# A change to a kernel

A Trainium2 kernel in raw Bass. Each change is traced through the code before it is run; then its result is given, and at the end why.

## The inputs

From the reference program:

~~~python
D_MODEL = 1024
BATCH = 1
SEQ = 512
DEPTH = 2
DEC_BATCH = 8
DEC_SEQ = 8
PAST_LEN = 512
PAGE_SIZE = 128
N_MIXERS = 2
N_NSA_LAYERS = (DEPTH + 1) // 2
N_GDN_LAYERS = DEPTH // 2
NSA_HEAD_DIM = 64
NSA_HEADS = D_MODEL // NSA_HEAD_DIM
NSA_KV_GROUPS = 4
NSA_Q_WIDTH = NSA_HEADS * NSA_HEAD_DIM
NSA_KV_WIDTH = NSA_KV_GROUPS * NSA_HEAD_DIM
NSA_N_KV = 6
NSA_CACHED = 4
NSA_IN = NSA_Q_WIDTH + NSA_N_KV * NSA_KV_WIDTH + 3 * NSA_HEADS
CMP_BLOCK = 32
CMP_STRIDE = 16
SEL_BLOCK = 64
SEL_TOP_N = 8
WINDOW = 512
NSA_Q_BLOCK = 64
FORCE_BONUS = 1e4
REL_BUCKETS = 32
REL_MAX_DIST = 128
GDN_HEAD_K = 128
GDN_HEAD_V = 128
GDN_QK_HEADS = D_MODEL // GDN_HEAD_K
GDN_V_HEADS = 2 * GDN_QK_HEADS
GDN_QK_W = GDN_QK_HEADS * GDN_HEAD_K
GDN_V_W = GDN_V_HEADS * GDN_HEAD_V
GDN_CONV = 4
GDN_CONV_CH = 2 * GDN_QK_W + GDN_V_W
GDN_IN = GDN_CONV_CH + GDN_V_W + 2 * GDN_V_HEADS
GDN_CHUNK = 64
FFN_HIDDEN = 4 * D_MODEL
RMS_EPS = 1e-6
NEG_INF = -1e30
~~~

The reference program's inputs, by name, type and shape:

~~~text
x_prompt: float32 [1, 512, 1024]
x_sample: float32 [8, 8, 1024]
cache_kv: float32 [1, 40, 128, 4, 4, 64]
cache_win: float32 [1, 8, 512, 2, 4, 64]
state_ssm: float32 [1, 8, 16, 128, 128]
state_conv: float32 [1, 8, 3, 4096]
page_table: int32 [8, 4]
rel_bias: float32 [32, 16]
norm_mix: float32 [2, 1024]
norm_ffn: float32 [2, 1024]
norm_final: float32 [1024]
nsa_w_in: float32 [1, 1024, 2608]
nsa_w_out: float32 [1, 1024, 1024]
nsa_cmp_w1: float32 [1, 2, 32, 64, 64]
nsa_cmp_w2: float32 [1, 2, 64, 64]
nsa_cmp_pe: float32 [1, 2, 32, 64]
gdn_w_in: float32 [1, 1024, 6176]
gdn_conv_w: float32 [1, 4, 4096]
gdn_a_log: float32 [1, 16]
gdn_dt_bias: float32 [1, 16]
gdn_norm_w: float32 [1, 128]
gdn_w_out: float32 [1, 2048, 1024]
ffn_w1: float32 [2, 1024, 4096]
ffn_w2: float32 [2, 4096, 1024]
~~~

## The kernel

This version passes the check below. Parts that the changes do not touch are left out, as marked.

~~~python
from contextlib import ExitStack
import numpy as np
import concourse.bass as bass
from concourse import mybir
F32 = mybir.dt.float32
I32 = mybir.dt.int32
ALU = mybir.AluOpType
ACT = mybir.ActivationFunctionType
AX = mybir.AxisListType.X
D = 1024
KD = D // 128
TP = 512
NSEQ, TD = 8, 8
TS = NSEQ * TD
T = TP + TS
PT = TP // 128
H, G, DH = 16, 4, 64
# ... lines 18 to 20 left out
CB, CST = 32, 16
# ... lines 22 to 27 left out
GH, GV = 8, 16
# ... lines 29 to 34 left out
def constants():
# ... lines 36 to 41 left out
    same = (i // 8 == j // 8)
    c["odd_of"], c["even_of"] = (i == (j | 1)), (i == j - j % 2)
# ... lines 44 to 51 stand in the diff
    out["lower_c"], out["upper_c"] = (i >= j).astype(np.float32), (i <= j).astype(np.float32)
    out["ident_c"] = (i == j).astype(np.float32)
# ... lines 54 to 87 left out
def release_semaphores(S, keep=()):
# ... lines 89 to 91 left out
    S.nc.all_engine_barrier(sem_only=True)
    S.held = kept
def keep_busy(S, times, bank, at=0):
    n = (512 - at) // 32
    for _ in range(times):
# ... lines 97 to 114 left out
        self.S, self.kslots = S, kslots
# ... lines 116 to 121 left out
def dense_prefetch(sp, S, nxt, prev=None):
# ... lines 123 to 144 left out
        per = 2 * d.body_groups()
# ... lines 146 to 152 left out
def dense_products(pe, S, d, moving, between=None):
# ... lines 154 to 156 left out
    def group(it, g):
        for ks in range(d.kslots):
# ... lines 159 to 161 left out
            if isinstance(it, int):
                pe.wait_ge(d.loaded[slot], 16 * (it * uses + v // SLOTS + 1))
            else:
                pe.wait_ge(d.loaded[slot], it * (16 * uses) + 16 * (v // SLOTS + 1))
            for m in range(2):
                pair = 2 * (g % 2) + m
                if ks == 0:
                    pe.wait_ge(d.bank_free, it * (2 * gb) + 2 * g + m + 1)
                for k in range(KD):
                    w = S.ring[:, slot, k * 256 + m * 128:k * 256 + m * 128 + 128]
                    x = moving(ks * KD + k)
                    first, last = ks == 0 and k == 0, ks == d.kslots - 1 and k == KD - 1
# ... lines 174 to 180 left out
        for it in range(iters):
# ... lines 182 to 204 left out
def dense_chunks(eng, S, d, emit, after=None, ready=None):
# ... lines 206 to 212 left out
    def body(it, groups):
        for g in range(groups):
            for m in range(2):
                eng.wait_ge(made, it * (2 * gb) + 2 * g + m + 1 + base)
# ... lines 217 to 236 left out
def norm_scalar(act, S, n, arrived=None):
# ... lines 238 to 250 left out
def norm_vector(dve, S, n, between=None):
# ... lines 252 to 271 left out
        S.pages_in = S.sem("pages_in")
# ... lines 273 to 297 left out
    rows = S.rows_dram[0:1, :]
# ... lines 299 to 303 left out
    near, rows = S.near_dram[0:1, :], S.rows_dram[0:1, :]
# ... lines 305 to 352 left out
    high = KD // 2
# ... lines 354 to 375 left out
def nsa_in_stage(S):
    nc = S.nc
    NS = NSEQ + 1
    STR = PAST // CST
    PP = NPG * NS
    HALF = CB // 4
    d = S.dense["nsa_in"]
    sem = S.sem
# ... lines 384 to 397 left out
        w2 = sb("cmp_w2", [128, 2, 128])
# ... lines 399 to 428 left out
        w1 = S.ring[:, 2:4].rearrange("p s (o i c) -> p s o i c", o=2, i=HALF)
# ... lines 430 to 432 left out
        columns = lambda u: NS * STR + (8 if u in (0, 2) else 0)
# ... lines 434 to 842 left out
        sem = S.sem
# ... lines 844 to 847 left out
        turned, turned_out, pv = sem("pa_turned"), sem("pa_turned_out"), sem("pa_pv")
        cmp_read, cstep, cexp, cready = sem("pa_cmp_read"), sem("pa_cstep"), sem("pa_cexp"), sem("pa_cready")
        cpv, o_done, o_out = sem("pa_cpv"), sem("pa_o_done"), sem("pa_o_out")
        S.keys_in, S.rows_in, S.blocks_in = ([sem(f"da_{k}_in{b}") for b in range(KV_BUFFERS)] for k in ("keys", "rows", "blocks"))
        vec, win_set, q_set, newb_set, news_set = sem("da_vec"), sem("da_win_set"), sem("da_q_set"), sem("da_newb_set"), sem("da_news_set")
# ... lines 853 to 872 left out
        slot, at = {}, 0
        for job in range(NJ):
# ... lines 875 to 881 left out
        chunk_no, at = {}, 0
# ... lines 883 to 896 left out
        def blocks_of(g):
            return [(0, i) for i in range(PT)] if g == 0 else (
                [(1, i) for i in range(1, PT)] if g == 1 else [(2, 2), (2, 3), (3, 3)])
# ... lines 900 to 1491 left out
        self.kind, self.part, self.index, self.units = kind, part, index, units
class Ended:
    def __init__(self, product, c11, c22, c21, c12, u3_set, blocks=4):
        self.product, self.blocks = product, blocks
# ... lines 1496 to 1507 left out
    blocks, u = [], 0
    for part in range(2):
# ... lines 1510 to 1520 left out
        sums = x_sum[:].rearrange("p a b t -> p (a b t)").rearrange("p (k t) -> p k t", t=T)
        self.sq = [sums[:, k] for k in range(6)] + [prod[:, 0, k] for k in range(2)]
        self.diag = prod[:, 1].rearrange("p a t -> p (a t)")[:, 0:640].rearrange("p (c t) -> p c t", c=5)
        self.columns = lambda kind: S.rstd[:, 1, 5 * kind:5 * kind + 5]
        flat = S.ps[:].rearrange("p b c -> p (b c)")
        self.sum = lambda c: flat[:, 384 * c:384 * c + 1]
        self.sums = flat[:, 0:1920].rearrange("p (c t) -> p c t", c=5)[:, :, 0]
        self.rows = S.pairs[:, 1]
        sem = lambda name: S.sem(f"final_{name}")
# ... lines 1530 to 1550 left out
    a_ = S.nc.scalar
# ... lines 1552 to 1577 left out
        mm = total(c)
# ... lines 1579 to 1623 left out
    sem = lambda name: S.sem(f"mlp{layer}_{name}")
    blocks = mlp_blocks()
# ... lines 1626 to 1898 left out
def add_seven_stage(S, name, pairs, q, nxt, room=None, back=None, block=None):
    nc = S.nc
    d = S.dense[name]
    sem = lambda k: S.sem(f"{name}_{k}")
    per = pairs // 4
    blocks = [range(per * i, per * i + per) for i in range(4)]
# ... lines 1905 to 1909 left out
        sums = [first_sums[:, 0], first_sums[:, 1], last_sum[:]]
# ... lines 1911 to 2052 left out
def gdn_in_stage(S):
# ... lines 2054 to 2056 left out
    sem = lambda name: S.sem(f"gi_{name}")
    NB = 16
    NT = PT + 1
# ... lines 2060 to 2065 left out
    with ExitStack() as ctx:
# ... lines 2067 to 2078 left out
        w0, w1 = sb("w0", [128, NT, GV]), sb("w1", [128, NT, GV])
# ... lines 2080 to 2095 left out
        gate_mm, gate_row, turned, gate, lut, cumsum_mm, zeroed = (
            sem(k) for k in ("gate_mm", "gate_row", "turned", "gate", "lut", "cumsum_mm", "zeroed"))
# ... lines 2098 to 2271 left out
        def _(act):
# ... lines 2273 to 2277 left out
            def first_tap(n, m):
# ... lines 2279 to 2285 left out
                a_.activation(cv[:, m, 0:CV], pre[:, 2 * (n % 2) + m, 0:CV], ACT.Copy,
                              scale=convw[:, 4 * h:4 * h + 1]).then_inc(tap0, 1)
# ... lines 2288 to 2313 left out
            for n in range(NB + 4):
                base = 4 * (n % 2)
                if n == 1:
                    act.wait_ge(mean_mm, 1)
                    for half in range(2):
                        a_.activation(root_tile[:, half * HT:half * HT + HT], S.ps[:, base + 1 + 2 * half, 0:HT], ACT.Sqrt,
                                      scale=1.0 / D, bias=S.eps[:]).then_inc(root, 1)
# ... lines 2321 to 2350 left out
                if n == 3:
                    act.wait_ge(gate, 5)
                    a_.activation(w1[:], w1[:], ACT.Exp).then_inc(lut, 1)
                    a_.activation(params[:, 0, :], params[:, 0, :], ACT.Exp).then_inc(lut, 1)
                if n == 4:
                    act.wait_ge(gate, 6)
                    a_.activation(w1[:], w1[:], ACT.Ln).then_inc(lut, 1)
# ... lines 2358 to 2365 left out
                if n < NB:
# ... lines 2367 to 2369 left out
                    a_.activation(prod[:, 0, 0:HT], S.ps[:, base, 0:HT], ACT.Copy).then_inc(c11, 1)
# ... lines 2371 to 2377 left out
        def _(pool):
# ... lines 2379 to 2391 left out
            def normalise(n):
                at = 2 * (n % 2)
# ... lines 2394 to 2416 left out
            def keep_last(n):
# ... lines 2418 to 2420 left out
                if n == NB - 1:
                    pool.wait_ge(last_normal, 2)
                    g.tensor_copy(S.conv_tail[:, :, 0:3], p[:, :, TP:TP + 3]).then_inc(last_set, 1)
                    g.tensor_copy(S.conv_tail[:, :, 3:].rearrange("p c (n t) -> p c n t", t=3),
                                  p[:, :, 3 + TP:].rearrange("p c (n t) -> p c n t", t=TD + 3)[:, :, :, TD:]).then_inc(last_set, 1)
                    return
                g.tensor_copy(last3[:, h:h + 2, :], p[:, :, TP:TP + 3]).then_inc(last_set, 1)
                g.tensor_copy(hist[:, h:h + 2, :].rearrange("p c (n t) -> p c n t", t=3),
                              p[:, :, 3 + TP:].rearrange("p c (n t) -> p c n t", t=TD + 3)[:, :, :, TD:]).then_inc(last_set, 1)
# ... lines 2430 to 2442 left out
        def _(dve):
# ... lines 2444 to 2498 left out
            for n in range(NB + 4):
# ... lines 2500 to 2511 left out
                if n == TURN + 1:
                    dve.wait_ge(turned, 1)
# ... lines 2514 to 2568 left out
                    dve.wait_ge(u2_set, n + 1)
                    v.tensor_tensor(prod[:, 0, HT:T], u2[:], c, ALU.add).then_inc(c12, 1)
            dve.wait_ge(unit, 16 - LATE)
# ... lines 2572 to 2578 stand in the diff
SHARED = 3 * 4 * HT
def late_root(S, e):
    return {12: S.state[:], 13: S.rstd[:, 0], 14: S.root2[:], 15: S.shared[:, 0:T]}[e]
# ... lines 2582 to 2586 left out
    def __init__(self, S, name, steps):
        self.order = {e: {step: i + 1 for i, step in enumerate(names)} for e, names in steps.items()}
        self.sem = {e: S.sem(f"{name}_{e}") for e in steps}
# ... lines 2590 to 2603 stand in the diff
def wait_step(eng, c, e, job, step=None):
# ... lines 2605 to 2612 stand in the diff
    return flat(t, rows)[:, rows * j:rows * j + rows]
def halves(a):
# ... lines 2615 to 2617 left out
def gdn_stage(S):
    nc = S.nc
    zd, out_d = S.dense["gdn_z"], S.dense["gdn_out"]
    with ExitStack() as ctx:
        sb = lambda name, shape: ctx.enter_context(nc.sbuf_tensor(name, shape, F32))
        sem = S.sem
        state = S.state[:, 0:512].rearrange("p (j v) -> p j v", j=4)
        zs = S.shared[:, 0:ZM_AT].rearrange("p (c t) -> p c t", c=4)
        small = S.shared[:, SMALL_AT:SMALL_AT + 24].rearrange("p (b k j) -> p b k j", b=2, k=3)
        names = ("a", "t", "tt", "u", "qk", "qdec", "kb", "vb", "kdec")
        tiles = sb("gdn_tiles", [128, 2, len(names), 4, 128])
# ... lines 2629 to 2637 stand in the diff
        C = [Counted(S, f"gdn_tile{p}", tile_steps(LEVELS)) for p in range(2)]
        Q = Counted(S, "gdn_seq", tile_steps(SEQ_LEVELS))
# ... lines 2640 to 2646 stand in the diff
        zm_zero, zm_k, zm_q, zm_used = sem("gdn_zm_zero"), sem("gdn_zm_k"), sem("gdn_zm_q"), sem("gdn_zm_used")
        seq_decayed, ue_set, ue_used, seq_mm, seq_add = (
            sem(f"gdn_{x}") for x in ("seq_decayed", "ue_set", "ue_used", "seq_mm", "seq_add"))
        block = ctx.enter_context(nc.Block(no_gpsimd_drain=True))
        rows_of = lambda c: TS if c is Q else 128
        blocks_of = lambda c: 1 if c is Q else 2
# ... lines 2653 to 2670 left out
        def _(sp):
            for hg in range(4):
# ... lines 2673 to 2675 left out
                wait_step(sp, C[1], "vec", hg * 2 + 1, "state3")
                sp.dma_start(S.out["state"][hg], state[:]).then_inc(state_out, 16)
# ... lines 2678 to 2690 left out
        def _(pool):
            g = nc.gpsimd
            def g_rows(c, b, i, job, hg, pr):
                rows = rows_of(c)
                prev, pj = before(b, hg, pr)
                wait_step(pool, prev, "pe", pj, "value" if prev is Q else "kcum")
                mask = S.c("incl_seq" if c is Q else "incl")[0:rows, 0:rows].unsqueeze(1).broadcast_to([rows, 4, rows])
                done(g.tensor_tensor(flat(buf[b]["t"], rows).rearrange("p (j t) -> p j t", j=4), mask,
                                     S.gdec[0:rows, i, 4 * hg:4 * hg + 4].unsqueeze(2).broadcast_to([rows, 4, rows]),
# ... lines 2700 to 2707 stand in the diff
                wait_step(pool, c, "pool", job, "pair_i")
            def first_inverse(c, b, job, name, mask):
# ... lines 2710 to 2716 stand in the diff
                w = wide[b]["qdec"][:, 0:4 * rows].rearrange("p (a e t) -> p a e t", a=2, e=2)
                wait_step(pool, c, "vec", job, "qk0")
                wait_step(pool, c, "act", job, "upto")
                done(g.tensor_tensor(w, w, qkv[:, 0:2, 128 * i:128 * i + rows].unsqueeze(2).broadcast_to([128, 2, 2, rows]),
                                     ALU.mult), c, "pool")
            def query_key(c, b, job):
                rows = rows_of(c)
                w = flat(buf[b]["qk"], rows).rearrange("p (j t) -> p j t", j=4)
# ... lines 2725 to 2730 stand in the diff
                    pool.wait_ge(z_out, 4 * hg + c + 1)
                    o = S.gq[:, 8 * hg + 4 + c]
# ... lines 2733 to 2751 left out
            for hg in range(4):
# ... lines 2753 to 2772 left out
                wait_step(pool, Q, "pe", hg, "value")
# ... lines 2774 to 2779 left out
        def _(pe):
            ident = S.c("ident")
            def tile_products(c, b, i, job, hg, pr, qkv):
                rows = rows_of(c)
                tok = slice(128 * i, 128 * i + rows)
                bank = lambda k: S.ps[0:rows, 4 * b + k, :]
# ... lines 2786 to 2797 left out
                if pr:
                    wait_step(pe, prev, "vec", pj, "state3")
# ... lines 2800 to 2806 left out
            def tile_front(c, b, i, job, hg, pr, qkv):
                rows, blocks = rows_of(c), blocks_of(c)
# ... lines 2809 to 2820 stand in the diff
                    pe.wait_ge(z_out, 4 * hg)
                done(nc.tensor.matmul(bank(3)[:, 0:w], after[0:rows, 0:rows], flat(B["t"], rows), start=True, stop=True), c, "pe")
                wait_step(pe, c, "act", job, "vb")
                done(nc.tensor.matmul(S.ps[:, 4 * b, 0:w], S.ones[0:rows, :], flat(B["t"], rows), start=True, stop=True), c, "pe")
                yield
                wait_step(pe, c, "act", job, "decay")
# ... lines 2827 to 2830 left out
                levels = levels_of(c)
                for n, lv in enumerate(levels):
                    if n == 0:
                        wait_step(pe, c, "act", job, "upto")
                        wait_step(pe, c, "vec", job, "a3")
                        wait_step(pe, c, "pool", job, "t")
# ... lines 2837 to 2887 stand in the diff
                B = buf[b]
                bank = lambda k: S.ps[:, 4 * b + k, :]
                col = lambda j: slice(128 * j, 128 * j + 128)
# ... lines 2891 to 2893 left out
                for j in range(4):
                    mm = nc.tensor.matmul(bank(0)[:, col(j)], inverse[:, b, j, :], B["vb"][:, j, :], start=j == 0, stop=i == 0,
                                          skip_group_check=True)
                if i:
                    yield
                    wait_step(pe, c, "act", job, "kcum")
                    wait_step(pe, C[1 - b], "vec", job if b else job - 1, "state3")
                    for j in range(4):
                        mm = nc.tensor.matmul(bank(0)[:, col(j)], B["a"][:, j, :], state[:, j, :], start=False, stop=True,
                                              skip_group_check=True)
                    done(mm, c, "pe")
                    wait_step(pe, c, "pool", job, "qdec")
                    for j in range(4):
                        mm = nc.tensor.matmul(bank(1)[:, col(j)], B["qdec"][:, j, :], state[:, j, :], start=j == 0,
                                              stop=False, skip_group_check=True)
                    done(mm, c, "pe")
                else:
                    done(mm, c, "pe")
                    wait_step(pe, c, "pe", job, "value")
# ... lines 2913 to 2917 left out
                    mm = nc.tensor.matmul(bank(2)[:, col(j)], B["kdec"][:, j, :], B["u"][:, j, :], start=True, stop=True)
                done(mm, c, "pe")
                wait_step(pe, c, "pool", job, "qk")
                for j in range(4):
                    mm = nc.tensor.matmul(bank(1)[:, col(j)], B["qk"][:, j, :], B["u"][:, j, :], start=i == 0, stop=True,
                                          skip_group_check=True)
# ... lines 2924 to 2930 left out
                    mm = nc.tensor.transpose(S.ps[:, 4 * b + 1, w * j:w * j + w], buf[b]["kb"][r, j, :], ident[r, r])
# ... lines 2932 to 2960 left out
            for hg in range(4):
# ... lines 2962 to 2966 left out
                for pr in range(2):
# ... lines 2968 to 2973 left out
                    first, second = [tile_back(c, b, i, job, norms_before(hg, pr)) for c, b, i, job in jobs(hg, pr)]
# ... lines 2975 to 2987 left out
                B = buf[0]
                wait_step(pe, N[0], "act", 2 * hg + 1, "out")
                pe.wait_ge(seq_in, hg * 16 + 16)
                for j in range(4):
                    cols = slice(128 * j, 128 * j + 128)
                    pe.wait_ge(zm_k, hg * 4 + j + 1)
                    pe.wait_ge(zm_q, hg * 4 + j + 1)
                    for n in range(4):
                        for part in range(2):
                            for s in (n, n + 4):
                                r = 64 * part + 32 * (s // 4)
# ... lines 2999 to 3006 stand in the diff
                wait_step(pe, Q, "pool", hg, "qk")
                for j in range(4):
                    mm = nc.tensor.matmul(S.ps[TS:128, 1, 128 * j:128 * j + 128], head(B["qk"], j, TS), B["u"][0:TS, j, :],
                                          start=False, stop=True, skip_group_check=True)
# ... lines 3011 to 3018 left out
                        mm = nc.tensor.matmul(S.ps[:, 2 * h, :], B["kdec"][r, j, :],
                                              ue[j % 2][r].rearrange("p n v -> p (n v)"), start=True, stop=True)
# ... lines 3021 to 3024 left out
                pe.sem_inc(Q.sem["pe"], 1)
# ... lines 3026 to 3034 left out
        def _(act):
            a_ = nc.scalar
            def tile_front(c, b, i, job, hg, pr):
                rows = rows_of(c)
                B, w = buf[b], 4 * rows
                prev, pj = before(b, hg, pr)
                wait_step(act, c, "pe", job, "vturn")
                wait_step(act, prev, "pe", pj, "value")
                if b and pr == 0:
                    wait_step(act, Q, "pe", hg)
# ... lines 3045 to 3052 left out
            def scaled_keys(c, b, i, job, hg, pr, name, factor):
                rows = rows_of(c)
                wait_step(act, c, "pe", job, "turned")
# ... lines 3056 to 3059 left out
                else:
                    wait_step(act, c, "pool", job, "tt")
                    if pr == 0:
                        wait_step(act, Q, "pe", hg)
                for j in range(4):
                    k = a_.activation(buf[b][name][0:rows, j, :], S.ps[0:rows, 4 * b + 3, 256 + 128 * (j // 2):384 + 128 * (j // 2)],
                                      ACT.Copy, scale=factor[0:rows, i, 4 * hg + j:4 * hg + j + 1])
# ... lines 3067 to 3078 stand in the diff
                yield
            def square(n, c, b, nj):
                r = slice(TS, 128) if n is NQ else slice(0, 128)
# ... lines 3082 to 3087 left out
            def out(n, b, nj, hg, pr):
# ... lines 3089 to 3091 left out
                done(a_.activation(S.gq[:, 8 * h + 4:8 * h + 8, 128 * i:128 * i + w],
                                   S.ps[:, 4 * b + 1, 0:4 * w].rearrange("p (j t) -> p j t", j=4), ACT.Copy,
                                   scale=S.gnormw[:, 0:1]), n, "act")
# ... lines 3095 to 3104 left out
            for hg in range(4):
                for pr in range(3):
# ... lines 3107 to 3115 left out
                    for c, b, i, job in jobs(hg, pr):
                        scaled_keys(c, b, i, job, hg, pr, "kdec", S.rest)
                    for n, _, b, nj in tail:
                        out(n, b, nj, hg, pr)
                    for c, b, i, job in jobs(hg, pr):
# ... lines 3121 to 3127 stand in the diff
                act.wait_ge(zm_zero, 1)
                for j in range(4):
                    act.wait_ge(zm_used, hg * 4 + j + 1)
                    z = a_.activation(bass.AP(S.shared, ZM_AT + 512 * (j % 2), [[SHARED, 128], [128, 2], [32 + TD, 4], [1, TD]]),
                                      S.ps[:, 3, TS * j:TS * j + TS].rearrange("p (a n t) -> p a n t", a=2, t=TD), ACT.Copy, scale=-1.0)
                    z.then_inc(zm_k, 1)
                act.wait_ge(zm_k, hg * 4 + 4)
                act.sem_inc(Q.sem["act"], 1)
                if hg == 3:
                    square(NQ, Q, 0, 3)
# ... lines 3138 to 3143 left out
        def _(dve):
            v = nc.vector
            def pair_weights(c, b, i, job, hg, pr):
                rows = rows_of(c)
# ... lines 3148 to 3159 stand in the diff
                prev, pj = before(b, hg, pr)
                wait_step(dve, c, "act", job, "decay")
                wait_step(dve, c, "pe", job, "kk")
                wait_step(dve, prev, "pe", pj, "value")
# ... lines 3164 to 3167 left out
            def query_key(c, b, job, hg, pr):
# ... lines 3169 to 3173 left out
                if pr == 0:
                    wait_step(dve, Q, "pe", hg)
                qk = S.ps[0:rows, 4 * b + 2, 2 * rows:4 * rows].rearrange("p (a t) -> p a t", a=2).unsqueeze(2).broadcast_to([rows, 2, 2, rows])
                done(v.tensor_tensor(pairs(flat(B_(b, "qk"), rows)), qk, pairs(flat(B_(b, "u"), rows)), ALU.mult), c, "vec")
            B_ = lambda b, k: buf[b][k]
# ... lines 3179 to 3204 stand in the diff
                v.reciprocal(tile, tile).then_inc(late_inverse, 1)
                dve.wait_ge(late_inverse, [*LATE_AT.values()].index(e) + 1)
# ... lines 3207 to 3211 left out
                done(v.tensor_reduce(small[r, b, 0, :], buf[b]["kb"][r], AX, ALU.add), n, "vec")
                yield
                wait_step(dve, n, "vec", nj, "square_sum")
                done(v.tensor_scalar(small[r, b, 1, :], small[r, b, 0, :], 1.0 / 128, EPS, ALU.mult, ALU.add), n, "vec")
# ... lines 3216 to 3220 left out
                done(v.tensor_tensor(buf[b]["kb"][r], S.ps[r, 4 * b + 1, :].rearrange("p (j v) -> p j v", j=4),
                                     small[r, b, 2, :].unsqueeze(2).broadcast_to([r.stop - r.start, 4, 128]), ALU.mult), n, "vec")
                yield
            def tile_back(c, b, i, job, hg):
                bank = lambda k: S.ps[:, 4 * b + k, :].rearrange("p (j v) -> p j v", j=4)
                wait_step(dve, c, "pe", job, "value")
                done(v.tensor_tensor(buf[b]["u"][:], bank(0), S.beta[:, i, 4 * hg:4 * hg + 4].unsqueeze(2).broadcast_to([128, 4, 128]),
                                     ALU.mult), c, "vec")
                wait_step(dve, c, "pe", job, "state_read")
                wait_step(dve, c, "pe", job, "state")
# ... lines 3231 to 3234 left out
                for j in range(4):
                    if i == 0:
                        done(v.tensor_copy(state[:, j, :], bank(2)[:, j, :]), c, "vec")
# ... lines 3238 to 3244 stand in the diff
                for pr in range(3):
                    tail = [norm_sum(n, b, nj) for n, _, b, nj in norms_before(hg, pr)]
# ... lines 3247 to 3268 left out
                B = buf[0]
                dve.wait_ge(zm_zero, 1)
                wait_step(dve, Q, "pool", hg, "qdec")
                qd = wide[0]["qdec"]
                for j in range(4):
                    dve.wait_ge(zm_used, hg * 4 + j + 1)
                    v.tensor_copy(bass.AP(S.shared, ZM_AT + 512 * (j % 2) + 256, [[SHARED, 128], [128, 2], [32 + TD, 4], [1, TD]]),
                                  qd[:, TS * j:TS * j + TS].rearrange("p (a n t) -> p a n t", a=2, t=TD)).then_inc(zm_q, 1)
                wait_step(dve, Q, "pe", hg, "value")
                done(v.tensor_tensor(B["u"][0:TS], S.ps[0:TS, 1, :].rearrange("p (j v) -> p j v", j=4),
                                     S.beta[0:TS, PT, 4 * hg:4 * hg + 4].unsqueeze(2).broadcast_to([TS, 4, 128]), ALU.mult), Q, "vec")
                wait_step(dve, Q, "vec", hg, "u")
                def by_sequence(j):
                    dve.wait_ge(ue_used, hg * 4 + j + 1)
                    v.tensor_tensor(ue[j % 2], B["u"][0:TS, j:j + 1, :].broadcast_to([TS, 4, 128]),
                                    S.c("seq_in_half")[0:TS, :].unsqueeze(2).broadcast_to([TS, 4, 128]), ALU.mult).then_inc(ue_set, 1)
# ... lines 3285 to 3290 left out
                for j in range(4):
# ... lines 3292 to 3294 left out
                    for h in range(2):
                        dve.wait_ge(seq_mm, hg * 8 + 2 * j + h + 1)
                        part = seq_state[:, j, 4 * h:4 * h + 4, :]
# ... lines 3298 to 3305 left out
def build(nc, dram, out):
    S = Tiles()
    S.nc, S.dram, S.out = nc, dram, out
    with ExitStack() as ctx:
        S.held = []
        S.sem = lambda name: new_semaphore(S, name)
        sb = lambda name, shape, dt=F32: ctx.enter_context(nc.sbuf_tensor(name, shape, dt))
        S.ps = ctx.enter_context(nc.psum_tensor("ps", [128, 8, 512], F32))
        S.pairs = S.ps[:].rearrange("p (a b) c -> p a b c", b=2)[:, :, :, 0:HT]
        S.x = sb("x", [128, KD, T])
        S.xn = sb("xn", [128, KD, T])
        S.ring = sb("ring", [128, SLOTS, 8 * 256])
        S.rstd = sb("rstd", [128, 2, T])
        S.ones = sb("ones", [128, 128])
        S.eps = sb("eps", [128, 1])
        S.cst = sb("cst", [128, dram["cst"].shape[1]])
        S.c = lambda name: S.cst[:, CCOL[name][0]:CCOL[name][1]]
        S.normw = sb("normw", [128, 5 * KD])
        S.near_dram = nc.dram_tensor("near_scratch", [H * 128, NEAR], F32)
        S.rows_dram = nc.dram_tensor("rows_scratch", [H * TD, ROW + 1], F32)
        S.gate_dram = nc.dram_tensor("gate_scratch", [TS, 3 * H], F32)
        S.x_dram = nc.dram_tensor("x_scratch", [128, KD * T], F32)
        S.dense = DenseStages(S, {"nsa_in": 1, "gdn_z": 1})
# ... lines 3329 to 3349 left out
        with ExitStack() as gdn:
            sbg = lambda name, shape: gdn.enter_context(nc.sbuf_tensor(name, shape, F32))
            S.gq = sbg("gdn_qkv", [128, 32, T])
            with ExitStack() as gates:
# ... lines 3354 to 3357 left out
                at = CCOL["cmp_mask"][0]
# ... lines 3359 to 3380 left out
def inputs_on_device(v):
# ... lines 3382 to 3411 left out
    w1 = v["nsa_cmp_w1"][0].reshape(2, 2, CST // 2, 2, DH, DH).transpose(3, 4, 0, 2, 1, 5)
    a["cmp_w1"] = np.stack([w1, w1[:, :, :, :, ::-1]], axis=3).reshape(128, 2, 2048)
    w2 = v["nsa_cmp_w2"][0].transpose(1, 0, 2)
# ... lines 3415 to 3419 left out
    rows = np.zeros((2, DH, 2, 2, CST // 2, 8), np.float32)
# ... lines 3421 to 3428 left out
    first = [4 * hg + k for hg, k in ((0, 0), (0, 1), (0, 2), (0, 3), (1, 0), (1, 1), (1, 2), (1, 3), (2, 0), (2, 1), (3, 0),
# ... lines 3430 to 3476 left out
~~~

## The check

Each version is built for the chip and then run in the instruction-level simulator with its race detector on. The run must end, and the outputs must be finite and agree with the reference within bounds. A version can fail by a data race, a semaphore race, a deadlock, NaN or inf, wrong values, a read of memory that it has not written, or a refusal by the build. The simulator fills memory that was never written with NaN and refuses most reads of bytes that still belong to an earlier tile. The race detector takes semaphore waits and drains, with what follows from them, as order. Queue order serves between TensorE's matmuls and transposes, except in the row-tile case below; on another engine it does not order a compute instruction's write after an earlier compute instruction's read, whatever the distance. It also counts as data races, when nothing orders them, two engines on one PSUM bank and 32-partition quadrant, reads included; two matmuls from different row tiles of one tiling mode into one bank and quadrant; and two Pool instructions in which different Q7 cores both read or both write the same 16 partitions, the cores being counted from each operand's start partition. A wait on an engine's compute instruction covers its earlier compute instructions. Most reads of SBUF or PSUM bytes last written under another tensor's name are refused, padding included.

## Change 1, to the kernel above

~~~diff
--- before.py
+++ after.py
@@ -44,8 +44,8 @@
     c["incl_seq"] = c["incl"] & same
     c["after_seq"] = c["after"] & same
     out = {k: v.astype(np.float32) for k, v in c.items()}
-    i, j = i % 64, j[:, 0:64]
-    for b in (2, 4, 8, 16, 32):
+    i, j = i % 32, j[:, 0:32]
+    for b in (2, 4, 8, 16):
         m = (i // (2 * b) == j // (2 * b)) & ((i // b) % 2 == 1) & ((j // b) % 2 == 0)
         out[f"merge{b}"] = -m.astype(np.float32)
     out["pair_c"] = -((i // 2 == j // 2) & (i != j)).astype(np.float32)
@@ -2572,7 +2572,7 @@
 NORM_TURN = 4
 LATE = 4
 LATE_AT = {(0, 0): 12, (0, 1): 15, (1, 0): 13, (1, 1): 14}
-LEVELS = (2, 4, 8, 16, 32)
+LEVELS = (2, 4, 8, 16)
 SEQ_LEVELS = (2, 4)
 ZM_AT = 4 * T
 SMALL_AT = ZM_AT + NSEQ * 128
@@ -2590,14 +2590,14 @@
 def tile_steps(levels):
     seq = levels == SEQ_LEVELS
     pe = ["vturn", "kk", "diff", "upto_row", "turned"]
-    vec = ["w0"] + ([] if seq else ["w1"]) + ["a0", "a1", "a2", "a3"]
+    vec = ["w0", "w1"] + ([] if seq else ["w2", "w3"]) + ["a0", "a1", "a2", "a3"]
     for n, b in enumerate(levels):
         pe += [f"p{b}", f"q{b}"]
-        vec += [f"u{b}"] + (["qk0"] if n == 0 else []) + ([] if seq and b == levels[-1] else [f"i{b}"]) + [f"it{b}"]
-    pe += ["kcum", "value", "out", "state"] if seq else ["p64", "q64", "kcum", "value", "state_read", "state", "out"]
-    vec += ["u"] if seq else ["u64", "u", "state0", "state1", "state2", "state3"]
-    act = ["vb", "decay", "upto", "kdec", "kb"] + ([] if seq else ["first", "high", "low"]) + ["kcum"]
-    return {"pe": pe, "vec": vec, "act": act, "pool": ["g_rows", "pair", "pair_i", "t", "tt", "qk", "qdec"]}
+        vec += [f"u{b}"] + (["qk0"] if n == 0 else []) + [f"i{b}"]
+    pe += ["kcum", "value", "out", "state"] if seq else ["p32", "q32", "p64", "q64", "kcum", "value", "state_read", "state", "out"]
+    vec += ["u"] if seq else ["u32", "t10", "u64", "u", "state0", "state1", "state2", "state3"]
+    act = ["vb", "decay", "upto", "kdec", "kb"] + ([] if seq else ["td0", "td1", "d0", "d1", "d2", "d3", "mid0", "mid1", "low"]) + ["kcum"]
+    return {"pe": pe, "vec": vec, "act": act, "pool": ["g_rows", "pair", "pair_i", "t", "tt", "qk"] + ([] if seq else ["corner"]) + ["qdec"]}
 NORM_STEPS = {"pe": ["out_turned"], "vec": ["square_sum", "mean", "rstd", "normed"], "act": ["square", "root", "out"]}
 def done(instr, c, e):
     instr.then_inc(c.sem[e], 1)
@@ -2605,8 +2605,10 @@
     n = len(c.order[e])
     k = 0 if step is None else c.order[e][step]
     eng.wait_ge(c.sem[e], job * n + (n + k))
-def compact(t, rows):
-    return t[0:rows].rearrange("p j t -> p (j t)")[:, 0:256].rearrange("p (j t) -> p j t", j=4)
+def compact(t, rows, at=0):
+    return t[0:rows].rearrange("p j t -> p (j t)")[:, at:at + 128].rearrange("p (j t) -> p j t", j=4)
+def quarters(rows):
+    return [slice(32 * q, 32 * q + 32) for q in range(rows // 32)]
 def flat(t, rows):
     return t[0:rows].rearrange("p j t -> p (j t)")[:, 0:4 * rows]
 def head(t, j, rows):
@@ -2629,9 +2631,10 @@
         buf = [{k: tiles[:, p, n] for n, k in enumerate(names)} for p in range(2)]
         wide = [{k: b[k].rearrange("p j t -> p (j t)") for k in names} for b in buf]
         inverse = tiles[:, :, names.index("tt")]
-        turned = lambda b, rows: wide[b]["t"][0:rows, 256:512].rearrange("p (j t) -> p j t", j=4)
+        turned = lambda b, rows: compact(buf[b]["t"], rows, 128)
+        update = lambda b, rows: compact(buf[b]["t"], rows, 256)
         pair = lambda b, rows: compact(buf[b]["kdec"], rows)
-        first_u = lambda b, rows: inverse[0:rows, b, :, 64:128]
+        quarter64 = lambda b, h: wide[b]["u"][h, 0:256].rearrange("p (j t) -> p j t", j=4)
         seq_state = S.x[:].rearrange("p k t -> p (k t)")[:, 0:4 * NSEQ * 128].rearrange("p (j n v) -> p j n v", j=4, n=NSEQ)
         zm = S.shared[:, ZM_AT:SMALL_AT].rearrange("p (j e n t) -> p j e n t", j=2, e=2, n=NSEQ)
         ue = [buf[1][k][0:TS] for k in ("vb", "qk")]
@@ -2640,7 +2643,7 @@
         N = [Counted(S, f"gdn_norm{p}", NORM_STEPS) for p in range(2)]
         NQ = Counted(S, "gdn_norm_seq", NORM_STEPS)
         xn_ready, z_out, gated = sem("gdn_xn_ready"), sem("gdn_z_out"), sem("gdn_gated")
-        upper_zero = sem("gdn_upper_zero")
+        corner_zero = sem("gdn_corner_zero")
         late_inverse, late_unit = sem("gdn_late_inverse"), sem("gdn_late_unit")
         state_out, seq_in, seq_out = sem("gdn_state_out"), sem("gdn_seq_in"), sem("gdn_seq_out")
         S.seq_stored = (seq_out, 64)
@@ -2700,8 +2703,8 @@
                                      ALU.mult), c, "pool")
             def pairs(c, b, job):
                 rows = rows_of(c)
-                wide_c = lambda name: S.c(name)[0:rows].unsqueeze(1).broadcast_to([rows, 4, 64])
-                wait_step(pool, c, "vec", job, "w0" if c is Q else "w1")
+                wide_c = lambda name: S.c(name)[0:rows].unsqueeze(1).broadcast_to([rows, 4, 32])
+                wait_step(pool, c, "vec", job, "w1" if c is Q else "w3")
                 done(g.tensor_tensor(pair(b, rows), pair(b, rows), wide_c("pair_c"), ALU.mult), c, "pool")
                 wait_step(pool, c, "pool", job, "pair")
                 done(g.tensor_tensor(pair(b, rows), pair(b, rows), wide_c("ident_c"), ALU.add), c, "pool")
@@ -2710,7 +2713,7 @@
                 rows = rows_of(c)
                 wait_step(pool, c, "pe", job, "upto_row")
                 out = compact(buf[b]["t"], rows) if name == "t" else turned(b, rows)
-                done(g.tensor_tensor(out, pair(b, rows), S.c(mask)[0:rows].unsqueeze(1).broadcast_to([rows, 4, 64]), ALU.mult),
+                done(g.tensor_tensor(out, pair(b, rows), S.c(mask)[0:rows].unsqueeze(1).broadcast_to([rows, 4, 32]), ALU.mult),
                      c, "pool")
             def query_decay(c, b, i, job, qkv):
                 rows = rows_of(c)
@@ -2725,6 +2728,8 @@
                 mask = S.c("incl_seq" if c is Q else "incl")[0:rows, 0:rows].unsqueeze(1).broadcast_to([rows, 4, rows])
                 wait_step(pool, c, "vec", job, "qk0")
                 done(g.tensor_tensor(w, w, mask, ALU.mult), c, "pool")
+                if c is not Q:
+                    done(g.memset(quarter64(b, slice(0, 32))[:, :, 32:64], 0.0), c, "pool")
             def gate(hg):
                 wait_step(pool, NQ, "act", hg, "out")
                 for c in range(4):
@@ -2809,12 +2814,12 @@
                 tok = slice(128 * i, 128 * i + rows)
                 bank = lambda k: S.ps[0:rows, 4 * b + k, :]
                 B, w = buf[b], 4 * rows
-                t, tt, u = compact(B["t"], rows), turned(b, rows), compact(B["u"], rows)
+                t, tt, u = compact(B["t"], rows), turned(b, rows), update(b, rows)
                 after = S.c("after_seq" if c is Q else "after")
                 prev, pj = before(b, hg, pr)
-                a = lambda j, r, s: flat(B["a"], rows)[64 * r:64 * r + 64, rows * j + 64 * s:rows * j + 64 * s + 64]
-                part = lambda x, j, r: x[64 * r:64 * r + 64, j, :]
-                to = lambda k, j, r, at=0: S.ps[64 * r:64 * r + 64, 4 * b + k, at + 64 * j:at + 64 * j + 64]
+                a = lambda j, r, s: flat(B["a"], rows)[r, rows * j + s.start:rows * j + s.stop]
+                to = lambda k, j, r, at=0: S.ps[r, 4 * b + k, at + 32 * j:at + 32 * j + 32]
+                low, high = slice(0, 64), slice(64, 128)
                 wait_step(pe, c, "pool", job, "g_rows")
                 wait_step(pe, prev, "act", pj, "kcum")
                 if b and pr == 0 and hg:
@@ -2837,51 +2842,67 @@
                     else:
                         wait_step(pe, c, "vec", job, f"i{levels[n - 1]}")
                     for j in range(4):
-                        for r in range(blocks):
-                            mm = nc.tensor.matmul(to(0, j, r), a(j, r, r), part(t, j, r), start=True, stop=True)
+                        for r in quarters(rows):
+                            mm = nc.tensor.matmul(to(0, j, r), a(j, r, r), t[r, j, :], start=True, stop=True)
                     done(mm, c, "pe")
                     yield
                     wait_step(pe, c, "vec", job, f"u{lv}")
                     if n == 0:
                         wait_step(pe, c, "pool", job, "tt")
-                    else:
-                        wait_step(pe, c, "vec", job, f"it{levels[n - 1]}")
-                    if not (c is Q and n == 1):
-                        for j in range(4):
-                            for r in range(1 if lv == LEVELS[-1] else blocks):
-                                nc.tensor.matmul(to(0, j, r, 256), part(tt, j, r), part(u if n else first_u(b, rows), j, r), start=True, stop=True)
                     if n == 0:
                         yield
                         wait_step(pe, c, "vec", job, "qk0")
+                    if not (c is Q and n == 1):
+                        for j in range(4):
+                            for r in quarters(rows):
+                                nc.tensor.matmul(to(2, j, r), tt[r, j, :], u[r, j, :], start=True, stop=True)
                     for j in range(4):
-                        for r in range(blocks):
-                            mm = nc.tensor.matmul(to(2, j, r), part(u if n else first_u(b, rows), j, r), part(tt, j, r),
-                                                  start=True, stop=True)
+                        for r in quarters(rows):
+                            mm = nc.tensor.matmul(to(2, j, r, 128), u[r, j, :], tt[r, j, :], start=True, stop=True)
                     done(mm, c, "pe")
                     yield
                 if c is not Q:
-                    wait_step(pe, c, "vec", job, "i32")
+                    q4 = quarters(128)
+                    wait_step(pe, c, "vec", job, "i16")
                     for j in range(4):
-                        mm = nc.tensor.matmul(to(0, j, 1), a(j, 0, 1), part(t, j, 0), start=True, stop=True)
+                        for r in (0, 2):
+                            mm = nc.tensor.matmul(to(0, j, q4[r + 1]), a(j, q4[r], q4[r + 1]), t[q4[r], j, :], start=True, stop=True)
+                    done(mm, c, "pe")
+                    yield
+                    wait_step(pe, c, "vec", job, "u32")
+                    for j in range(4):
+                        nc.tensor.matmul(to(2, j, q4[1]), tt[q4[1], j, :], u[q4[1], j, :], start=True, stop=True)
+                        for r in (0, 2):
+                            mm = nc.tensor.matmul(to(2, j, q4[r], 128), u[q4[r + 1], j, :], tt[q4[r + 1], j, :], start=True, stop=True)
+                    done(mm, c, "pe")
+                    yield
+                    wait_step(pe, c, "vec", job, "t10")
+                    wait_step(pe, c, "act", job, "td1")
+                    wait_step(pe, c, "pool", job, "corner")
+                    for j in range(4):
+                        mm = nc.tensor.matmul(S.ps[high, 4 * b, 64 * j:64 * j + 64], a(j, low, high), quarter64(b, low)[:, j, :], start=True, stop=True)
                     done(mm, c, "pe")
                     yield
                     wait_step(pe, c, "vec", job, "u64")
+                    wait_step(pe, c, "act", job, "mid1")
+                    pe.wait_ge(corner_zero, 3)
                     for j in range(4):
-                        mm = nc.tensor.matmul(to(2, j, 0), part(u, j, 1), part(tt, j, 1), start=True, stop=True)
+                        mm = nc.tensor.matmul(S.ps[low, 4 * b + 2, 256 + 64 * j:320 + 64 * j], quarter64(b, high)[:, j, :], inverse[high, b, j, high],
+                                              start=True, stop=True)
                     done(mm, c, "pe")
                     yield
                     wait_step(pe, c, "act", job, "low")
-                    pe.wait_ge(upper_zero, 1)
                     for j in range(4):
                         mm = nc.tensor.matmul(S.ps[:, 4 * b + 3, 128 * j:128 * j + 128], B["kb"][:, j, :], inverse[:, b, j, :],
                                               start=True, stop=True)
                     done(mm, c, "pe")
                 else:
                     wait_step(pe, c, "act", job, "kb")
-                    wait_step(pe, c, "vec", job, f"it{levels[-1]}")
+                    wait_step(pe, c, "vec", job, f"i{levels[-1]}")
                     for j in range(4):
-                        mm = nc.tensor.matmul(S.ps[:, 4 * b + 3, 64 * j:64 * j + 64], B["kb"][0:64, j, :], part(tt, j, 0),
-                                              start=True, stop=True)
+                        for r in quarters(TS):
+                            mm = nc.tensor.matmul(S.ps[:, 4 * b + 3, 64 * j + r.start:64 * j + r.stop], B["kb"][r, j, :], tt[r, j, :],
+                                                  start=True, stop=True)
                     done(mm, c, "pe")
                 yield
             def tile_back(c, b, i, job, before_it):
@@ -2999,8 +3020,9 @@
                                 mm = nc.tensor.matmul(S.ps[r:r + 32, 1, cols], zm[:, j % 2, part, s, :], seq_state[:, j, s, :],
                                                       start=j == 0 and n == 0, stop=False, skip_group_check=True)
                     mm.then_inc(zm_used, 1)
-                    mm = nc.tensor.matmul(S.ps[0:TS, 1, cols], turned(0, TS)[:, j, :], B["vb"][0:TS, j, :], start=False,
-                                          stop=True, skip_group_check=True)
+                    for r in quarters(TS):
+                        mm = nc.tensor.matmul(S.ps[r, 1, cols], turned(0, TS)[r, j, :], B["vb"][r, j, :], start=False,
+                                              stop=True, skip_group_check=True)
                 done(mm, Q, "pe")
                 fill(1)
                 wait_step(pe, Q, "vec", hg, "u")
@@ -3067,12 +3089,19 @@
                 done(k, c, "act")
             def tile_end(c, b, job):
                 B = buf[b]
-                wait_step(act, c, "vec", job, "it32")
-                for r in range(2):
-                    h = slice(64 * r, 64 * r + 64)
-                    done(a_.activation(inverse[h, b, :, h], turned(b, 128)[h], ACT.Copy), c, "act")
+                q4 = quarters(128)
+                wait_step(act, c, "vec", job, "i16")
+                for q in range(2):
+                    done(a_.activation(quarter64(b, q4[q])[:, :, q4[q]], compact(B["t"], 128)[q4[q]], ACT.Copy), c, "act")
+                for q in q4:
+                    done(a_.activation(inverse[q, b, :, q], turned(b, 128)[q], ACT.Copy), c, "act")
+                yield
+                wait_step(act, c, "pe", job, "q32")
+                for q in (0, 2):
+                    done(a_.activation(inverse[q4[q], b, :, q4[q + 1]], S.ps[q4[q], 4 * b + 2, 128:256].rearrange("p (j t) -> p j t", j=4), ACT.Copy), c, "act")
+                yield
                 wait_step(act, c, "pe", job, "q64")
-                done(a_.activation(inverse[0:64, b, :, 64:128], S.ps[0:64, 4 * b + 2, 0:256].rearrange("p (j t) -> p j t", j=4), ACT.Copy), c, "act")
+                done(a_.activation(inverse[0:64, b, :, 64:128], S.ps[0:64, 4 * b + 2, 256:512].rearrange("p (j t) -> p j t", j=4), ACT.Copy), c, "act")
                 yield
                 wait_step(act, c, "pe", job, "kcum")
                 done(a_.activation(wide[b]["a"], S.ps[:, 4 * b + 3, :], ACT.Copy, scale=-1.0), c, "act")
@@ -3121,7 +3150,7 @@
                         scaled_keys(c, b, i, job, hg, pr, "kb", S.upto)
                     if pr < 2:
                         ends = [tile_end(c, b, job) for c, b, i, job in jobs(hg, pr)]
-                        for _ in range(2):
+                        for _ in range(4):
                             for f in ends:
                                 next(f)
                 wait_step(act, Q, "pe", hg, "kcum")
@@ -3148,12 +3177,11 @@
                 prev, pj = before(b, hg, pr)
                 wait_step(dve, c, "pe", job, "kk")
                 wait_step(dve, prev, "pe", pj)
-                for r in range(blocks_of(c)):
-                    h = slice(64 * r, 64 * r + 64)
+                for h in quarters(rows):
                     kk = S.ps[h, 4 * b + 2, 0:2 * rows].rearrange("p (a t) -> p a t", a=2)[:, :, h].unsqueeze(2)
                     w = S.pairw[h, i, 4 * hg:4 * hg + 4].rearrange("p (a e) -> p a e", a=2).unsqueeze(3)
                     done(v.tensor_tensor(pair(b, rows)[h].rearrange("p (a e) t -> p a e t", a=2),
-                                         kk.broadcast_to([64, 2, 2, 64]), w.broadcast_to([64, 2, 2, 64]), ALU.mult), c, "vec")
+                                         kk.broadcast_to([32, 2, 2, 32]), w.broadcast_to([32, 2, 2, 32]), ALU.mult), c, "vec")
             def front(c, b, i, job, hg, pr):
                 rows = rows_of(c)
                 B = buf[b]
@@ -3179,26 +3207,34 @@
             def merge(c, b, i, job, hg, pr):
                 rows = rows_of(c)
                 B = buf[b]
-                t, tt, u = compact(B["t"], rows), turned(b, rows), compact(B["u"], rows)
-                bank = lambda k, at=0: S.ps[0:rows, 4 * b + k, at:at + 256].rearrange("p (j t) -> p j t", j=4)
+                tt, u = turned(b, rows), update(b, rows)
+                both = wide[b]["t"][0:rows, 0:256]
+                bank = lambda k, at=0: S.ps[0:rows, 4 * b + k, at:at + 128].rearrange("p (j t) -> p j t", j=4)
                 levels = levels_of(c)
                 for n, lv in enumerate(levels):
                     wait_step(dve, c, "pe", job, f"p{lv}")
-                    done(v.tensor_tensor(u if n else first_u(b, rows), bank(0), S.c(f"merge{lv}")[0:rows].unsqueeze(1).broadcast_to([rows, 4, 64]), ALU.mult),
-                         c, "vec")
+                    done(v.tensor_tensor(u, bank(0), S.c(f"merge{lv}")[0:rows].unsqueeze(1).broadcast_to([rows, 4, 32]), ALU.mult), c, "vec")
                     yield
                     wait_step(dve, c, "pe", job, f"q{lv}")
                     if n == 0:
                         wait_step(dve, c, "pool", job, "tt")
-                    if not (c is Q and n == 1):
-                        h = slice(0, 64 if lv == LEVELS[-1] else rows)
-                        done(v.tensor_tensor(t[h], t[h], bank(0, 256)[h], ALU.add), c, "vec")
-                    done(v.tensor_tensor(tt, tt, bank(2), ALU.add), c, "vec")
-                    wait_step(dve, c, "vec", job, f"it{lv}")
+                    if c is Q and n == 1:
+                        done(v.tensor_tensor(tt, tt, bank(2, 128), ALU.add), c, "vec")
+                    else:
+                        done(v.tensor_tensor(both, both, S.ps[0:rows, 4 * b + 2, 0:256], ALU.add), c, "vec")
+                    wait_step(dve, c, "vec", job, f"i{lv}")
                     yield
                 if c is not Q:
+                    q1 = slice(32, 64)
+                    wait_step(dve, c, "pe", job, "p32")
+                    done(v.tensor_scalar(u, bank(0), -1.0, None, ALU.mult), c, "vec")
+                    yield
+                    wait_step(dve, c, "pe", job, "q32")
+                    done(v.tensor_copy(quarter64(b, q1)[:, :, 0:32], bank(2)[q1]), c, "vec")
+                    yield
                     wait_step(dve, c, "pe", job, "p64")
-                    done(v.tensor_scalar(u[64:128], bank(0)[64:128], -1.0, None, ALU.mult), c, "vec")
+                    done(v.tensor_scalar(quarter64(b, slice(64, 128)), S.ps[64:128, 4 * b, 0:256].rearrange("p (j t) -> p j t", j=4), -1.0, None,
+                                         ALU.mult), c, "vec")
                     yield
             def unit_length(e):
                 c, tile = unit_chunk(e), late_root(S, e)
@@ -3238,7 +3274,9 @@
                     else:
                         done(v.scalar_tensor_tensor(out=state[:, j, :], in0=state[:, j, :], scalar=S.total[:, i, 4 * hg + j:4 * hg + j + 1],
                                                     in1=bank(2)[:, j, :], op0=ALU.mult, op1=ALU.add), c, "vec")
-            v.memset(inverse[64:128, :, :, 0:64], 0.0).then_inc(upper_zero, 1)
+            v.memset(inverse[64:128, :, :, 0:64], 0.0).then_inc(corner_zero, 1)
+            v.memset(inverse[32:64, :, :, 0:32], 0.0).then_inc(corner_zero, 1)
+            v.memset(inverse[96:128, :, :, 64:96], 0.0).then_inc(corner_zero, 1)
             for c in (*C, Q, *N, NQ):
                 dve.sem_inc(c.sem["vec"], len(c.order["vec"]))
             for hg in range(4):
~~~

### Trace

1. The hunks, in order.
- Constants: `merge{b}`, `pair_c`, `lower_c`, `upper_c`, `ident_c` become 32 columns wide, rows taken as `i % 32`.
- `LEVELS` loses 32.
- `tile_steps`: vec gains `w2`, `w3`, `u32`, `t10` and loses `it{b}`; pe gains `p32`, `q32`; act gets nine end steps; pool gains `corner`.
- `compact` gives 128 columns from `at`; new `quarters`.
- `turned` is `t` columns 128:256, `update` is `t` 256:384, `quarter64` is `u` 0:256; `first_u` goes.
- `upper_zero` becomes `corner_zero`.
- Pool: masks 32 wide, waits on `w1`/`w3`, a memset of `quarter64[0:32, :, 32:64]`.
- PE `tile_front`: 32×32 matmuls per quarter into banks `4b` and `4b+2`; new `p32`, `q32`; `p64`, `q64` rewritten; the Q `kcum` split by quarter into bank `4b+3`.
- PE sequence value: split by quarter into bank 1.
- ACT `tile_end`: copies per quarter, four yields, loop of 4.
- DVE `pair_weights`, `merge`, three memsets on `inverse`.

2. Do the step lists match the increments?
- vec, prompt job: `quarters(128)` gives 4 `done` calls, `w0` to `w3`. For Q, `rows` is 64, giving `w0`, `w1`.
- Each level gives one `u` and one add, named `i{b}`. After them come `u32`, `t10`, `u64`, in the code's order.
- pe: `p32`, `q32`, `p64`, `q64`, `kcum`, one `done` each.
- act: 2 + 4 + 2 + 1 = 9 before `kcum`, matching `td0` to `low`. `tile_end` has four yields and `range(4)` takes four.
- pool: `corner` follows `qk` in `query_key`; the list puts `qdec` after it, as before for `qk`.
- `corner_zero` gets three increments and the wait is for 3.

PE `tile_front` and DVE `merge` each gain two yields. The loops that drive them (lines 2962 to 2973, 3247 to 3268) are left out, so nothing is concluded about them.

3. Are the 32×32 level matmuls free of bank conflict? `to(0, j, r)` is `S.ps[r, 4b, 32j:32j+32]`, with `a(j, r, r)` and `t[r, j, :]` on partitions `r`. For j = 0 the tiles are row 0 to quadrant 0, row 32 to quadrant 1, row 64 to quadrant 2, row 96 to quadrant 3. For j = 3 it is the same at columns 96:128. Each quadrant of bank `4b` is written by a single row tile. The `q` groups into bank `4b+2`, columns 0:128 and 128:256, map likewise. All carry `start=True, stop=True`, so cleared bits cost no partial sum. These groups are clean.

4. `p32`: r = 0 is row tile 0 into quadrant 1; r = 2 is row tile 64 into quadrant 3 of bank `4b`. The two differ in quadrant. The earlier writers of those quadrants were `p16` from row tiles 32 and 96. `wait_step(pe, c, "vec", job, "i16")` follows DVE's wait on `q16`, which covers `p16`, so they are ordered.

`q32`: row 32 goes to quadrant 1 (columns 0:128), row 32 to quadrant 0, row 96 to quadrant 2, all in bank `4b+2`. No quadrant has two row tiles inside the group, and the wait on `u32` comes after `p32` and `q16`. Afterwards DVE `t10` reads quadrant 1 while ACT `mid0`, `mid1` read quadrants 0 and 2 of that bank, which are distinct.

5. Who writes the new SBUF reads?
- `u32` reads `bank(0)` on all 128 partitions; quadrants 0 and 2 hold `p16` results, written and finite, and only quarters 1 and 3 of `u` are used.
- `quarter64(b, low)` for `p64`: [0:32, 0:32] by `td0`, [32:64, 32:64] by `td1`, [32:64, 0:32] by `t10`, [0:32, 32:64] by `corner`. All three waits stand before the matmuls.
- `inverse[high, b, j, high]` for `q64`: `d2`, `d3`, `mid1` and the third memset, closed by the waits on `mid1` and `corner_zero >= 3`.
- `q64` writes quadrants 0 and 1 of bank `4b+2`: `t10` was awaited before `p64`, and `mid1` covers `mid0`.
- The overwrite of `u`, which held the decay: `corner` waits on `qk0`. ACT waits on `i16`, which is later than `qk0` in the vec order. Both writes follow the last printed read.

6. `update` moved into `t`, which PE reads whole as `flat(B["t"], rows)` in `diff` and `upto_row`. The first write, `u2`, waits on `p2`, a later PE instruction, so those reads are covered. The removed waits on `it{lv}` are replaced by `i{lv}`, which now marks the add over `both`, columns 0:256, holding `t` and `tt` together, or, at the Q job's level 4, the add over `tt` alone. The q2 matmuls into bank `4b+2` now both stand behind the wait on `qk0`, the DVE reader of that bank.

7. The Q `kcum`, with b = 0 and `TS` = 64:
`for r in quarters(TS): mm = nc.tensor.matmul(S.ps[:, 4 * b + 3, 64 * j + r.start:64 * j + r.stop], B["kb"][r, j, :], tt[r, j, :], ...)`.
- j = 0, r = 0:32: operands start at partition 0, output is bank 3, partitions 0 to 127, columns 0:32.
- j = 0, r = 32:64: operands start at partition 32, output is bank 3, partitions 0 to 127, columns 32:64.
- j = 3 repeats this at columns 192:224 and 224:256.

The Trainium skill, "TensorE: Matmul & The Clock Gate", states that the tile row comes from the start partition of the operands, so these are row tiles 0 and 32 of one 32×128 mode. Does anything order them? The waits on `kb` and `i4` stand before the `j` loop, and the only `done` comes after it. Between the two matmuls there is queue order alone, which the check does not accept across row tiles of one tiling mode in one bank and quadrant. Disjoint columns do not help: the Trainium skill, "PSUM — Partial Sum Buffer", states that different row tiles may not write one bank at the same time and that such a pair in one bank and quadrant raises the collision error. The old code used one matmul over `B["kb"][0:64, j, :]`, a single row tile. The new pair shares all four quadrants of bank 3 with no semaphore between: a data race, first at hg = 0.

8. The sequence value split: `S.ps[r, 1, cols]` takes row tile 0 into quadrant 0 and row tile 32 into quadrant 1, distinct from each other. The `zm` matmuls before them use all 128 rows, another tiling mode. `start=False` adds onto the columns that the `zm` matmuls of the same j have just written. No fault shows in these lines.

9. Legality: the DVE pairs `both, both` with a PSUM input, and `u` from `bank(0)` with an SBUF mask, each take one PSUM tensor. The Pool memset targets SBUF partitions 0:32. No tensor grows, and `cst` narrows. Whether the builder accepts a row tile at partition 96 cannot be read from the printed lines; the rule cited in step 7 allows 0, 32, 64 and 96.

10. Weighing. Steps 2 to 6, 8 and 9 close on printed waits, apart from the unseen driver loops of step 2. Step 7 gives a conflict that holds on every schedule, since the two matmuls are adjacent with no wait, and it is reached in the first Q job, before any output is compared. A hang from the unseen loops is possible but unsupported. The forecast is a PSUM bank conflict between row tiles 0 and 32 in bank 3, reported as a data race.

Verdict before the run: it fails with a data race (chance of passing: 6 in 100).

### Result

The version failed with a data race.

~~~text
PsumBankConflict: PSUM bank conflict (core 0): PE WRITE(ps) and the earlier PE WRITE(ps) both use PSUM bank 3, partitions 0-31, and nothing orders them: the earlier instruction is PE instruction #4386 and engine PE is only synchronized with PE instructions through #4383. PSUM collision: two Tensor Engine matmuls from different row tiles (stationary operands at SBUF partitions 0 and 32, tiling mode 32x128) write the same PSUM bank quadrant (partitions 0-127 and 0-127) without ordering. The PE array runs different row tiles of one tiling mode concurrently; on trn2 this is NRT error 1004 (PSUM_COLLISION) at 4 or more fp32 columns per matmul and silently wrong sums at 1-2 columns.
Prior Instruction I-13085 :  PE Matmult wait:S[gdn_seq_vec]>=23 out=[dt.float32@ps_set+1536:[[4096, 128], [1, 32]]] in=[dt.float32@gdn_tiles_set+640:[[9216, 32], [1, 32]], dt.float32@gdn_tiles_set+3072:[[9216, 32], [1, 128]]] start_tensor_calc=True stop_tensor_calc=True tile_size=(32, 128) tile_position=(0, 0) 
Current Instruction I-13086 :  PE Matmult out=[dt.float32@ps_set+1568:[[4096, 128], [1, 32]]] in=[dt.float32@gdn_tiles_set+295552:[[9216, 32], [1, 32]], dt.float32@gdn_tiles_set+297984:[[9216, 32], [1, 128]]] start_tensor_calc=True stop_tensor_calc=True tile_size=(32, 128) tile_position=(32, 0) 
~~~

## Trying a fix

Step 7 found this. I-13085 and I-13086 are the j = 0 `kcum` matmuls for `quarters(TS)`, row tiles 0 and 32, columns 0:32 and 32:64 of bank 3; PE is synchronized only through #4383, so #4386 is uncovered. A repair must complete one quarter's matmuls before the other's start.

~~~diff
--- before.py
+++ after.py
@@ -2595,5 +2595,5 @@
         pe += [f"p{b}", f"q{b}"]
         vec += [f"u{b}"] + (["qk0"] if n == 0 else []) + [f"i{b}"]
-    pe += ["kcum", "value", "out", "state"] if seq else ["p32", "q32", "p64", "q64", "kcum", "value", "state_read", "state", "out"]
+    pe += ["kcum0", "kcum", "value", "out", "state"] if seq else ["p32", "q32", "p64", "q64", "kcum", "value", "state_read", "state", "out"]
     vec += ["u"] if seq else ["u32", "t10", "u64", "u", "state0", "state1", "state2", "state3"]
     act = ["vb", "decay", "upto", "kdec", "kb"] + ([] if seq else ["td0", "td1", "d0", "d1", "d2", "d3", "mid0", "mid1", "low"]) + ["kcum"]
@@ -2900,9 +2900,11 @@
                     wait_step(pe, c, "act", job, "kb")
                     wait_step(pe, c, "vec", job, f"i{levels[-1]}")
-                    for j in range(4):
-                        for r in quarters(TS):
+                    for r in quarters(TS):
+                        if r.start:
+                            wait_step(pe, c, "pe", job, "kcum0")
+                        for j in range(4):
                             mm = nc.tensor.matmul(S.ps[:, 4 * b + 3, 64 * j + r.start:64 * j + r.stop], B["kb"][r, j, :], tt[r, j, :],
                                                   start=True, stop=True)
-                    done(mm, c, "pe")
+                        done(mm, c, "pe")
                 yield
             def tile_back(c, b, i, job, before_it):
~~~

With `r` outermost, the four row-tile-0 matmuls end in `kcum0`, and PE waits for that count before row tile 32 writes bank 3. The group's last matmul covers its earlier ones. `kcum` remains the second increment, so ACT still sees both quarters. The new step moves later Q counts by one; named waits follow, but a left-out fixed count would not. The sequence stage and later head groups had not run, so a hidden second fault is the larger risk. Chance of passing: 80 in 100.

The patched version passed the check.

The pass confirms the cause and that the added Q step left no count wrong, in the simulator; the patched version was not run on a chip. It cures the fault: one row tile's writes finish before the other's begin. "A repair must complete one quarter's matmuls" is too strong: separate banks, with the ACT read changed to match, would also remove the conflict. The forecast's fixed count was a guess at left-out lines. Its "by one" is also wrong: by `wait_step`, the PE counts of Q move by `hg + 1`, and by one more from `kcum` on, because the step list of every job is one longer.

## Why change 1 failed

The Trainium skill, "PSUM — Partial Sum Buffer", gives the rule: different row tiles of one tiling mode writing one bank and quadrant at once collide, with error 1004 from 4 fp32 columns up. These write 32 columns, so a chip would be harmed too. Before the change each `j` had one 64-row matmul over `B["kb"][0:64, j, :]`, always the same row tile, for which queue order was enough.

The trace in hindsight. Step 7 decided it. Step 2 is false where it says that PE `tile_front` and DVE `merge` each gain two yields: `LEVELS` lost the level 32 and its two yields, and the explicit 32 steps put two back. In the printed lines a prompt job makes 14 yields in PE from the level loop on and 11 in `merge`, as before, and a Q job is unchanged. Step 1 likewise counts `u32`, `p32` and `q32` as gained, though the old loop over `LEVELS` already made those names. Neither error touches the fault.

Step 2 left the driver loops unseen, and its placing of `corner` before `qdec` rested on a left-out call order. The patched version changes only the Q `kcum` loop and the Q step list, so its pass settles those doubts in the simulator, and with them step 9's row tile at partition 96, which builds. No second fault showed.

To carry over. When a matmul's contraction rows are split into smaller pieces, list row tile, bank and output quadrants for each piece: pieces from different row tiles of one tiling mode that share a quadrant of one bank need another bank or quadrant, or a semaphore wait or an explicit drain between them, whatever their columns.
